# A change to a kernel

A Trainium2 kernel in raw Bass. Each change is traced through the code before it is run; then its result is given, and at the end why.

## The inputs

From the reference program:

~~~python
D_MODEL = 1024
BATCH = 1
SEQ = 1024
DEPTH = 1
D_MIX = D_MODEL
D_REC = D_MIX // 2
N_REC_BLOCKS = 8
REC_BLOCK = D_REC // N_REC_BLOCKS
CONV_WIDTH = 4
RGLRU_C = 8.0
D_ATT = D_MIX - D_REC
HEAD_DIM = 64
N_HEADS = D_ATT // HEAD_DIM
Q_BLOCK = 128
D_IN_PROJ = 2 * D_REC + 3 * D_ATT + N_HEADS
N_EXPERTS = 32
TOP_K = 4
D_EXPERT = D_MODEL
SWIGLU_LIMIT = 7.0
SWIGLU_ALPHA = 1.702
EXPERT_BLOCK = 128
EPS = 1e-6
kernel_name = "hybrid_rglru_fox_moe_layer"
_drawn_inputs = setup_inputs
def setup_inputs(seed: int = 0) -> dict:
    key = jax.random.key(seed)
    ks = jax.random.split(key, 24)
    f32 = jnp.float32
    L = DEPTH
    def nrm(k, shape, scale):
        return jax.random.normal(k, shape, f32) * scale
    a0 = jax.random.uniform(ks[9], (L, D_REC), f32, 0.9, 0.999)
    sig = a0 ** (1.0 / RGLRU_C)
    rg_lambda = jnp.log(sig) - jnp.log1p(-sig)
    return {
        "x": nrm(ks[0], (BATCH, SEQ, D_MODEL), 1.0),
        "ln1_w": 1.0 + nrm(ks[1], (L, D_MODEL), 0.02),
        "w_in": nrm(ks[2], (L, D_MODEL, D_IN_PROJ), D_MODEL ** -0.5),
        "conv_w": nrm(ks[3], (L, CONV_WIDTH, D_REC), CONV_WIDTH ** -0.5),
        "conv_b": nrm(ks[4], (L, D_REC), 0.02),
        "w_rg_a": nrm(ks[5], (L, N_REC_BLOCKS, REC_BLOCK, REC_BLOCK), REC_BLOCK ** -0.5),
        "b_rg_a": nrm(ks[6], (L, D_REC), 0.02),
        "w_rg_i": nrm(ks[7], (L, N_REC_BLOCKS, REC_BLOCK, REC_BLOCK), REC_BLOCK ** -0.5),
        "b_rg_i": nrm(ks[8], (L, D_REC), 0.02),
        "rg_lambda": rg_lambda,
        "b_forget": jax.random.uniform(ks[10], (L, N_HEADS), f32, 1.0, 4.0),
        "q_norm_w": 1.0 + nrm(ks[11], (L, HEAD_DIM), 0.02),
        "k_norm_w": 1.0 + nrm(ks[12], (L, HEAD_DIM), 0.02),
        "rec_out_norm_w": 1.0 + nrm(ks[13], (L, D_REC), 0.02),
        "attn_out_norm_w": 1.0 + nrm(ks[14], (L, D_ATT), 0.02),
        "w_out": nrm(ks[15], (L, D_MIX, D_MODEL), D_MIX ** -0.5),
        "ln2_w": 1.0 + nrm(ks[16], (L, D_MODEL), 0.02),
        "w_router": nrm(ks[17], (L, D_MODEL, N_EXPERTS), D_MODEL ** -0.5),
        "b_router": nrm(ks[18], (L, N_EXPERTS), 0.01),
        "w_gate_up": nrm(ks[19], (L, N_EXPERTS, D_MODEL, 2 * D_EXPERT), D_MODEL ** -0.5),
        "b_gate_up": nrm(ks[20], (L, N_EXPERTS, 2 * D_EXPERT), 0.02),
        "w_down": nrm(ks[21], (L, N_EXPERTS, D_EXPERT, D_MODEL), D_EXPERT ** -0.5),
        "b_down": nrm(ks[22], (L, N_EXPERTS, D_MODEL), 0.02),
    }
def setup_inputs(seed=0):
    import zlib
    import numpy as np
    out = dict(_drawn_inputs(seed))
    spreads = {}
    factors = {'b_rg_a': 4.714,
     'b_rg_i': 4.983,
     'q_norm_w': 2.759,
     'k_norm_w': 2.759,
     'b_gate_up': 6.825,
     'b_down': 7.832}
    for name, (base, spread) in spreads.items():
        noise = np.random.default_rng([zlib.crc32(name.encode()), seed]).standard_normal(out[name].shape)
        drawn = base * np.exp(spread * noise) if base else spread * noise
        out[name] = __import__('jax').numpy.asarray(drawn.astype(out[name].dtype))
    for name, factor in factors.items():
        out[name] = (out[name] * factor).astype(out[name].dtype)
    return out
~~~

## The kernel

This version passes the check below. Parts that the changes do not touch are left out, as marked.

~~~python
from contextlib import ExitStack
import concourse.bass as bass
from concourse import mybir
P = 128
D = 1024
S = 1024
T = S // P
KT = D // P
DR = 512
CT = DR // P
H, HD = 8, 64
TAPS = 4
# ... lines 13 to 18 left out
EPS = 1e-6
# ... lines 20 to 25 left out
KIB = 1024
# ... lines 27 to 30 left out
        self.eng, self.sem, self.n = eng, sem, 0
# ... lines 32 to 35 left out
def stage_a(nc, m, a):
    with ExitStack() as ctx:
        def at(name, shape, dt, off):
            return nc.alloc_sbuf_tensor_at("A_" + name, shape, dt, offset=m.base + off)
        def sem(name):
            m.done_sems.append(nc.alloc_semaphore(name="A_" + name))
            return m.done_sems[-1]
        def psum(name, shape):
            return ctx.enter_context(nc.psum_tensor("A_" + name, shape, F32))
# ... lines 45 to 62 left out
        square = at("square", [P, S], F32, o)
# ... lines 64 to 110 left out
        qk_s, sq_s, ms_mm, ms_s, rs_s, qkn_s = (sem(n) for n in ("qk_s", "sq_s", "ms_mm", "ms_s", "rs_s", "qkn_s"))
        tables, hi_s, mid_s, rest_s, rs_mm = (sem(n) for n in ("tables", "hi_s", "mid_s", "rest_s", "rs_mm"))
# ... lines 113 to 142 left out
        def _(pool):
# ... lines 144 to 152 left out
            for row, src in ((40, a.q_norm_w), (41, a.k_norm_w)):
                for half in range(2):
                    pool.dma_start(prm_rows[row:row + 1, half * HD:(half + 1) * HD], src).then_inc(prm_in, 16)
            pool.dma_start(bf[:], a.b_forget[0:1, :].to_broadcast([P, H])).then_inc(wf_in, 16)
# ... lines 157 to 189 left out
        def _(act):
            step = Chain(act, act_step)
            def split_hi(n):
                act.wait_ge(w_in_s[n % 3], 16 * (n // 3 + 1))
                if n < 16:
                    if n >= 2:
                        act.wait_ge(proj_s, n - 1)
                    act.activation(w_hi[n % 2][:], w_st[n % 3][:], ACT.Copy).then_inc(whi_s, 1)
                else:
                    if n == 16:
                        act.wait_ge(rec_s, CT)
                    act.activation(v_hi[:, :, (n - 16) * P:(n - 15) * P], w_st[n % 3][:], ACT.Copy).then_inc(whi_s, 1)
# ... lines 202 to 206 left out
            def root(t):
                act.wait_ge(rstd_pre, t + 1)
                act.activation(rstd[:, t:t + 1], ss[:, t:t + 1], ACT.Sqrt).then_inc(rstd_ok, 1)
            def h_part(g):
                half, k = g // KT, g % KT
                act.wait_ge(turned, g + 1)
                act.activation(h_hi[:, k, half * 512:(half + 1) * 512], p_g[g % 2][:, g // 2 % 2, :], ACT.Copy,
                               scale=ln1[:, k:k + 1]).then_inc(h_hi_s, 1)
# ... lines 215 to 231 left out
            def recur(c):
# ... lines 233 to 245 left out
                act.activation(rgate[:], rgate[:], ACT.Tanh, scale=decay_pos[:, c:c + 1]).then_inc(tanh_s, 1)
                act.activation(denom[:], decay[:], ACT.Square).then_inc(tanh_s, 1)
                act.wait_ge(var_s, c + 1)
                act.activation(denom[:], denom[:], ACT.Sqrt).then_inc(sqrt_s, 1)
            for n in range(16):
# ... lines 251 to 254 left out
                if n < 8 and n % 2 == 0:
# ... lines 256 to 258 left out
                    act.activation(u_pad[:, TAPS - 1:TAPS - 1 + S], pin, ACT.Copy).then_inc(u_s, 1)
                    if n == 0:
# ... lines 261 to 265 left out
                        act.activation(zexp[:, 0:CT], zabs[:, 0:CT], ACT.Exp, scale=-1.0).then_inc(lam_exp, 1)
# ... lines 267 to 274 left out
                else:
# ... lines 276 to 278 left out
                    act.activation(m.qk[:, j, :], pin, ACT.Copy).then_inc(qk_s, 1)
                    act.wait_ge(qk_s, j + 1)
                    act.activation(square[:], m.qk[:, j, :], ACT.Square).then_inc(sq_s, 1)
# ... lines 282 to 290 left out
                    if j == 1:
                        act.wait_ge(lam_abs, 2)
                        act.activation(zexp, zabs, ACT.Exp, scale=-1.0).then_inc(lam_exp, 1)
# ... lines 294 to 296 left out
                    elif j == 6:
                        act.wait_ge(rec_ms, 1)
                        act.activation(rec_rs[:], rec_rs[:], ACT.Sqrt).then_inc(rec_root, 1)
# ... lines 300 to 304 left out
            act.wait_ge(ms_s, 1)
            act.activation(rs[:], rs[:], ACT.Sqrt).then_inc(rs_s, 1)
            act.wait_ge(rs_s, 1)
            act.activation(rs_b[0:NR, :], rs[:], ACT.Copy).then_inc(hi_s, 1)
            act.wait_ge(rest_s, 1)
            act.activation(rs_b[32:32 + NR, :], rs[:], ACT.Copy).then_inc(mid_s, 1)
            act.wait_ge(c_zero, 1)
            act.wait_ge(c_s, 1)
            act.activation(m.c_b[0:H, :], c_row[:], ACT.Copy).then_inc(c_hi_s, 1)
            for t in range(T):
                act.wait_ge(v_mm, t + 1)
                act.activation(m.v[:, t, :], p_in[(t // 2) % 2][:, t % 2, :], ACT.Copy).then_inc(v_act, 1)
                if t == 0:
                    act.wait_ge(c_rest, 1)
                    act.activation(m.c_b[32:32 + H, :], c_row[:], ACT.Copy).then_inc(c_mid_s, 1)
        @block.vector
        def _(dve):
# ... lines 322 to 327 left out
            def log1p_exp(w, turn):
                e, one, diff, mask, log = (q[:, 0:w] for q in (zexp, zone, zdiff, zmask, zlog))
                dve.wait_ge(lam_exp, turn)
                dve.tensor_scalar(one, e, 1.0, None, ALU.add).then_inc(lam_one, 1)
                dve.wait_ge(lam_one, turn)
# ... lines 333 to 338 left out
                dve.wait_ge(lam_log, turn)
                step(dve.tensor_tensor(log, log, diff, ALU.mult))
                step(dve.tensor_tensor(log, log, mask, ALU.add))
            def mean(t):
                dve.wait_ge(squared, t + 1)
                step(dve.tensor_scalar(ss[:, t:t + 1], ss[:, t:t + 1], 1.0 / D, EPS, ALU.mult, ALU.add))
                dve.reciprocal(ss[:, t:t + 1], ss[:, t:t + 1]).then_inc(rstd_pre, 1)
# ... lines 346 to 381 left out
            def norm_qk(j):
                dve.wait_ge(rs_mm, j + 1)
# ... lines 384 to 386 left out
            def forget():
                dve.wait_ge(f_turned, 1)
                zz = z.rearrange("p (t h) -> p t h", h=H)
                dve.tensor_tensor(zz, p_g[1][:, 1, 0:T * H].rearrange("p (t h) -> p t h", h=H),
                                  bf[:].unsqueeze(1).to_broadcast([P, T, H]), ALU.add).then_inc(z_s, 1)
# ... lines 392 to 405 left out
            for n in range(16):
# ... lines 407 to 442 left out
                elif n == 13:
                    dve.wait_ge(rec_mm, 1)
                    step(dve.tensor_scalar(rec_rs[:], p_g[1][:].rearrange("p a b -> p (a b)"), EPS, None, ALU.add))
                    dve.reciprocal(rec_rs[:], rec_rs[:]).then_inc(rec_ms, 1)
# ... lines 447 to 457 left out
            dve.reciprocal(rs[:], rs[:]).then_inc(ms_s, 1)
# ... lines 459 to 473 left out
        def _(pe):
# ... lines 475 to 480 left out
            pe.transpose(p_g[1][:, 1, 0:50], prm_rows[0:50, :], m.ident[0:50, 0:50]).then_inc(prm_mm, 1)
            def turn(g):
                half, k = g // KT, g % KT
                pe.wait_ge(normed, 4 * half + 4)
                if g == 3:
                    pe.wait_ge(prm_s, 1)
                if g >= 4:
                    pe.wait_ge(h_lo_s, g - 3)
                for t in range(4):
                    ins = pe.transpose(p_g[g % 2][:, g // 2 % 2, t * P:(t + 1) * P],
                                       x_rows[:, 4 * half + t, k * P:(k + 1) * P], m.ident[:])
                ins.then_inc(turned, 1)
# ... lines 493 to 508 left out
            def mean_squares(j):
# ... lines 510 to 512 left out
                for g in range(QG):
                    ins = pe.matmul(p_g[0][32 * g:32 * g + NR, 0, 0:QW], m.head_cols[:, NR - 2 - 2 * j:2 * NR - 2 - 2 * j],
                                    square[:, g * QW:(g + 1) * QW], start=j == 0, stop=j == 2 * CT - 1)
                ins.then_inc(ms_mm, 1)
            def rec_squares():
                pe.wait_ge(rec_add, CT - 1)
                for half in range(2):
                    ins = pe.matmul(p_g[1][:, half, :], m.rec_ones[:], rec_all[:, half * 512:(half + 1) * 512],
                                    start=True, stop=True)
                ins.then_inc(rec_mm, 1)
            def spread_root(j):
# ... lines 524 to 531 left out
                ins.then_inc(rs_mm, 1)
            def gates(c):
# ... lines 534 to 539 left out
                for half in range(2):
                    for g, w in enumerate((wa, wi)):
                        for b in range(2):
                            r, o_ = slice(b * HD, (b + 1) * HD), (b + g) % 2 * HD
                            ins = pe.matmul(p_g[g][o_:o_ + HD, half, :], w[r, c, :],
                                            conv[c % 2][r, half * 512:(half + 1) * 512], start=True, stop=True)
                ins.then_inc(rg_mm, 1)
            for g in range(KT):
                turn(g)
            for k in range(KT):
                turn(KT + k)
# ... lines 551 to 568 left out
            for t in range(T):
                ins = pe.transpose(p_g[1][:, 1, t * H:(t + 1) * H], f_t[:, t * P:(t + 1) * P], m.ident[0:H, 0:H])
# ... lines 571 to 581 left out
            for t in range(T):
                ins = pe.transpose(p_g[1][0:H, t // 4, (t % 4) * P:(t % 4 + 1) * P], m.logf[:, t * H:(t + 1) * H],
                                   m.ident[:])
# ... lines 585 to 601 left out
def stage_b(nc, m, a):
    with ExitStack() as ctx:
        def at(name, shape, dt, off):
            return nc.alloc_sbuf_tensor_at("B_" + name, shape, dt, offset=m.base + off)
        def sem(name):
            return ctx.enter_context(nc.semaphore("B_" + name))
# ... lines 608 to 614 left out
        row_inv = at("row_inv", [P, T * H], F32, 202 * KIB + 512)
        probs_s = [at(f"probs_s{i}", [P, S // 2], F32, (160 + 2 * i) * KIB) for i in range(2)]
        square = at("square", [P, CT, 2 * P], F32, 196 * KIB)
        p_s = [ctx.enter_context(nc.psum_tensor(f"B_p_s{i}", [P, S], F32)) for i in range(2)]
        p_t = ctx.enter_context(nc.psum_tensor("B_p_t", [P, S], F32))
        p_o = [ctx.enter_context(nc.psum_tensor(f"B_p_o{i}", [P, DR], F32)) for i in range(2)]
# ... lines 621 to 627 stand in the diff
        NS = 4 * NU
        blocks = [(T - 1 - q, q) for q in range(T // 2)]
        def where(n):
            u, e = n // 4, n % 4
            return blocks[u // 4][e // 2], 2 * (u % 4) + e % 2
        def tile_of(n):
            u, e = n // 4, n % 4
            return (slim if e >= 2 else wide)[(2 * u + e % 2) % 3]
        def last_use(n):
            e, q = n % 4, 2 * (n // 4) + n % 2 - 3
            return None if q < 0 else 4 * (q // 2) + q % 2 + (2 if e >= 2 else 0)
        def turned_of(n):
            return (probs_s if n % 4 >= 2 else probs_t)[n % 2]
# ... lines 641 to 646 stand in the diff
            if h < 2:
                return [p_s[h][:, 0:512], p_s[h][:, 512:S]]
            return [p_t[:, 0:512], p_t[:, 512:S]] if h % 2 == 0 else [p_o[0][:], p_o[1][:]]
        block = ctx.enter_context(nc.Block())
        @block.sync
        def _(sp):
            for k in range(KT - 2):
                if k:
                    sp.wait_ge(wo_in, 16 * k)
                if k == 5:
                    sp.wait_ge(cs_mm, H)
                sp.dma_start(wo_raw[:, k, :], a.w_out[0, k * P:(k + 1) * P, :]).then_inc(wo_in, 16)
        @block.tensor
        def _(pe):
            def spread(h):
                if h >= 4:
                    if h - 2 in BY_DVE:
                        pe.wait_ge(cs_dve, BY_DVE[h - 2])
                    else:
                        pe.wait_ge(cs_act, BY_ACT[h - 2])
                for half, out in enumerate(spread_home(h)):
                    ins = pe.matmul(out, m.sel[:, h:h + 1].to_broadcast([3 * 32, P]),
                                    m.c_b[:, half * 512:(half + 1) * 512], start=True, stop=True)
                ins.then_inc(cs_mm, 1)
            def score_pair(n):
                i, h = where(n)
                L = P * (i + 1)
                if n:
                    pe.wait_ge(score_s, n)
                for c0 in range(0, L, 512):
                    c1 = min(c0 + 512, L)
                    for e in range(2):
                        r = slice(e * HD, (e + 1) * HD)
                        pe.matmul(p_s[e][:, c0:c1], m.qk[r, h // 2, i * P:(i + 1) * P],
                                  m.qk[r, CT + h // 2, c0:c1], start=True, stop=True)
                for e in range(2):
                    pe.matmul(p_s[e][:, L - P:L], m.ident_b[:], m.mask_b[:], start=False, stop=True,
# ... lines 684 to 714 stand in the diff
                                        turned_of(n + e)[:, b * P:(b + 1) * P], start=b == 0, stop=b == i,
                                        skip_group_check=True)
                ins.then_inc(pv_mm, 1)
            def sums(q):
# ... lines 719 to 726 stand in the diff
            pe.wait_ge(cs_dve, BY_DVE[0])
            pe.wait_ge(cs_act, BY_ACT[1])
            score_pair(0)
# ... lines 730 to 734 left out
            for u in range(NU):
                n = 4 * u
                if u + 1 < NU:
                    score_pair(n + 4)
# ... lines 739 to 750 stand in the diff
            sums(T // 2 - 1)
        @block.scalar
        def _(act):
            def key_rows(h):
                act.wait_ge(cs_mm, h + 1)
                for half, src in enumerate(spread_home(h)):
                    ins = act.activation(c_key[:, h, half * 512:(half + 1) * 512], src, ACT.Copy)
                ins.then_inc(cs_act, 1)
            def exps(n):
                L = P * (where(n)[0] + 1)
# ... lines 761 to 772 stand in the diff
                    act.wait_ge(sum_mm, q)
                for side in range(2):
                    act.activation(square[:, :, side * P:(side + 1) * P], m.att[:, :, rows_of(q, side)],
# ... lines 776 to 778 left out
            exps(0)
            exps(1)
            key_rows(5)
# ... lines 782 to 797 stand in the diff
                    act.activation(m.wo_hi[:, k, :], wo_raw[:, k, :], ACT.Copy).then_inc(wo_hi_s, 1)
                if u % 4 == 0 and u:
                    squares(u // 4 - 1)
            squares(T // 2 - 1)
        @block.vector
        def _(dve):
# ... lines 804 to 809 left out
            def subtract(n):
                i, h = where(n)
                L = P * (i + 1)
                dve.wait_ge(score_mm, n + 1)
                if n < 16:
                    if h in BY_DVE:
                        dve.wait_ge(cs_dve, BY_DVE[h])
# ... lines 817 to 823 stand in the diff
                dve.wait_ge(score_s, n + 1)
# ... lines 825 to 853 stand in the diff
            key_rows(4)
# ... lines 855 to 863 stand in the diff
                if u:
                    out_rows(u - 1, 1)
                keep_turned(n + 1)
# ... lines 867 to 874 stand in the diff
                    dve.tensor_tensor(m.wo_lo[:, k, :], wo_raw[:, k, :], f32(m.wo_hi[:, k, :]),
                                      ALU.subtract).then_inc(wo_lo_s, 1)
                if u % 4 == 1 and u > 4:
# ... lines 878 to 883 stand in the diff
            return nc.alloc_sbuf_tensor_at("C_" + name, shape, dt, offset=m.base + off)
        def sem(name):
            return ctx.enter_context(nc.semaphore("C_" + name))
# ... lines 887 to 891 left out
        br_row = at("br_row", [P, E_], F32, 61 * KIB)
        h2t = [at(f"h2t{i}", [P, KT, P], F32, (96 + 4 * i) * KIB) for i in range(2)]
        x2 = [at(f"x2{i}", [P, D], F32, (104 + 4 * i) * KIB) for i in range(2)]
# ... lines 895 to 908 stand in the diff
        h2_s, h2_mm, h2t_s, log_mm, log_s = (sem(n) for n in ("h2_s", "h2_mm", "h2t_s", "log_mm", "log_s"))
        sum_out = [sem(f"sum_out{i}") for i in range(2)]
        x2_out, h2_out = [sem(f"x2_out{i}") for i in range(2)], [sem(f"h2_out{i}") for i in range(2)]
# ... lines 912 to 914 left out
        def _(sp):
            for i in range(2):
                k = KT - 2 + i
                sp.dma_start(wo_raw[:, k, :], a.w_out[0, k * P:(k + 1) * P, :]).then_inc(wo_in[i], 16)
            sp.dma_start(ln2_row[:], a.ln2_w[0:1, :].to_broadcast([P, D])).then_inc(in_s, 16)
            sp.dma_start(w_router[:], a.w_router[0].rearrange("(k p) n -> p k n", p=P)).then_inc(in_s, 16)
            sp.dma_start(br_row[:], a.b_router[0:1, :].to_broadcast([P, E_])).then_inc(in_s, 16)
# ... lines 922 to 955 left out
            step(pool.memset(m.limit[:, 0:1], float(CHUNK)))
            pool.memset(m.ones_f[:], 1.0).then_inc(tables, 1)
        @block.scalar
# ... lines 959 to 965 stand in the diff
                act.wait_ge(wo_in[i], 16)
                act.activation(m.wo_hi[:, k, :], wo_raw[:, k, :], ACT.Copy).then_inc(wo_hi_s, 1)
            for g in range(2 * CT):
                c, half = g % CT, g // CT
                r = slice(half * 512, (half + 1) * 512)
                act.wait_ge(att_n, g + 1)
                act.activation(mix_hi[:, CT + c, r], m.att[:, c, r], ACT.Copy).then_inc(mix_hi_s, 1)
            for t in range(T):
# ... lines 974 to 982 left out
                act.activation(x2_rs[:, t:t + 1], x2_ss[:, t:t + 1], ACT.Sqrt).then_inc(x2_ok, 1)
# ... lines 984 to 986 left out
                act.activation(h2t[t % 2][:, 0:4, :].rearrange("p k n -> p (k n)"), p_m[0][:], ACT.Copy).then_inc(h2t_s, 1)
                act.activation(h2t[t % 2][:, 4:8, :].rearrange("p k n -> p (k n)"), p_m[1][:], ACT.Copy).then_inc(h2t_s, 1)
        @block.vector
        def _(dve):
            step = Chain(dve, dve_step)
# ... lines 992 to 1003 stand in the diff
                        dve.wait_ge(wo_hi_s, i + 1)
                        dve.tensor_tensor(m.wo_lo[:, k, :], wo_raw[:, k, :], f32(m.wo_hi[:, k, :]),
                                          ALU.subtract).then_inc(wo_lo_s, 1)
                for c in range(CT):
                    dve.wait_ge(mix_hi_s, CT + 4 * half + c + 1)
                    dve.tensor_tensor(mix_lo[:, CT + c, r], m.att[:, c, r], f32(mix_hi[:, CT + c, r]),
                                      ALU.subtract).then_inc(mix_lo_s, 1)
            dve.wait_ge(in_s, 48)
            def logits(t):
# ... lines 1013 to 1019 left out
                step(dve.tensor_tensor(m.picked[:, q, :], m.iota_e[:].unsqueeze(1).to_broadcast([P, TOPK, E_]),
                                       m.idx_f[:, q].unsqueeze(2).to_broadcast([P, TOPK, E_]), ALU.is_equal))
                step(dve.tensor_reduce(m.chosen[:, t, :], m.picked[:, q, :].rearrange("p k e -> p e k"), AX.X, ALU.add))
                step(dve.tensor_copy(m.chosen_b[:, t, :], m.chosen[:, t, :]))
            for t in range(T):
# ... lines 1025 to 1029 left out
                dve.tensor_tensor(x2[t % 2][:], p_o[t % 2][:], x_res[t % 2][:], ALU.add).then_inc(x2_s, 1)
                dve.wait_ge(x2_sq, t + 1)
                step(dve.tensor_scalar(x2_ss[:, t:t + 1], x2_ss[:, t:t + 1], 1.0 / D, EPS, ALU.mult, ALU.add))
                dve.reciprocal(x2_ss[:, t:t + 1], x2_ss[:, t:t + 1]).then_inc(x2_pre, 1)
# ... lines 1034 to 1043 left out
        def _(pe):
            def part(t, ks):
                r = slice(t * P, (t + 1) * P)
                for half in range(2):
                    w = slice(half * 512, (half + 1) * 512)
                    for k in ks:
                        if t == 0 and k < CT:
                            pe.wait_ge(mix_lo_s, k + 1)
                        o_ = p_o[t % 2][:, w]
# ... lines 1053 to 1060 left out
            def att_part(t):
                if t == 0:
                    pe.wait_ge(wo_lo_s, 2)
                pe.wait_ge(mix_lo_s, 3 * CT if t >= 4 else 2 * CT)
                part(t, range(CT, 2 * CT)).then_inc(out_mm, 1)
            def turn(t):
                pe.wait_ge(h2_s, t + 1)
                if t:
                    pe.wait_ge(h2t_s, 2 * t)
                for k in range(KT):
                    ins = pe.transpose(p_m[k // 4][:, (k % 4) * P:(k % 4 + 1) * P], h2[t % 2][:, k * P:(k + 1) * P],
                                       m.ident[:])
                ins.then_inc(h2_mm, 1)
            def route(t):
# ... lines 1075 to 1077 left out
                elif t == 0:
                    pe.wait_ge(in_s, 48)
                for k in range(KT):
# ... lines 1081 to 1086 stand in the diff
                elif t >= 2:
                    rec_part(t)
                att_part(t)
                if t:
                    turn(t - 1)
# ... lines 1092 to 1094 left out
            turn(T - 1)
            route(T - 1)
def stage_d(nc, m, a):
# ... lines 1098 to 1102 left out
    with ExitStack() as ctx:
        place = [16 * NSLOT * KIB]
        gaps = [(112 * KIB, 124 * KIB), (144 * KIB, 152 * KIB)]
        def at(name, shape, dt):
            n = 4
            for s_ in shape[1:]:
                n *= s_
            off = place[0]
            for lo, hi in gaps:
                if off < hi and off + n > lo:
                    off = hi
            place[0] = off + -(-n // 64) * 64
            assert place[0] <= 186 * KIB - 8 * KIB or off >= 181 * KIB or place[0] <= 180 * KIB
            return nc.alloc_sbuf_tensor_at("D_" + name, shape, dt, offset=m.base + off)
        def sem(name):
            return ctx.enter_context(nc.semaphore("D_" + name))
# ... lines 1119 to 1170 left out
        def _(act):
# ... lines 1172 to 1174 left out
            act.activation(m.bias[:], p_b[:, 0:24, :].rearrange("p j e -> p e j"), ACT.Copy).then_inc(bias_s, 1)
        @block.vector
        def _(dve):
            step = Chain(dve, dve_step)
            dve.tensor_tensor(ex[:], m.top8[:, :, 0:TOPK], m.top8[:, :, 0:1].to_broadcast([P, T, TOPK]),
# ... lines 1180 to 1182 left out
            step(dve.tensor_tensor(four[:], cnt[:].unsqueeze(1).to_broadcast([P, S // CHUNK, E_]),
                                   m.fulls[:].unsqueeze(2).to_broadcast([P, S // CHUNK, E_]), ALU.is_ge))
# ... lines 1185 to 1187 left out
            step(dve.tensor_tensor(over[:], rem[:].unsqueeze(1).to_broadcast([P, NV + 1, E_]),
                                   m.limit[:].unsqueeze(2).to_broadcast([P, NV + 1, E_]), ALU.is_gt))
# ... lines 1190 to 1213 left out
            step(dve.tensor_tensor(past_full[:], p_pos[:], full_rows[:].unsqueeze(1).to_broadcast([P, T, E_]), ALU.is_ge))
            step(dve.tensor_tensor(place_in[:], p_pos[:], base_full[:].unsqueeze(1).to_broadcast([P, T, E_]), ALU.add))
            step(dve.tensor_tensor(past_full[:], past_full[:], jump[:].unsqueeze(1).to_broadcast([P, T, E_]), ALU.mult))
            step(dve.tensor_tensor(place_in[:], place_in[:], past_full[:], ALU.add))
            step(dve.tensor_tensor(slot_of[:].rearrange("p (t k) e -> p t k e", k=TOPK),
                                   m.picked[:].rearrange("p (t k) e -> p t k e", k=TOPK),
                                   place_in[:].unsqueeze(2).to_broadcast([P, T, TOPK, E_]), ALU.mult))
# ... lines 1221 to 1226 left out
            for g in range(TK // GROUP):
                w = slice(GROUP * g, GROUP * (g + 1))
                dve.tensor_tensor(one_lo[:, w, :], m.iota_lo[:].unsqueeze(1).to_broadcast([P, GROUP, P]),
# ... lines 1230 to 1252 left out
        def _(pe):
# ... lines 1254 to 1267 left out
            pe.matmul(p_eid[0:1, :], eid[:], m.ident[:], start=True, stop=True).then_inc(eid_mm, 1)
# ... lines 1269 to 1284 left out
def stage_e(nc, m, a, fast):
# ... lines 1286 to 1300 left out
    with ExitStack() as ctx:
        def at(name, shape, dt, off):
            return nc.alloc_sbuf_tensor_at(tag + "_" + name, shape, dt, offset=m.base + off)
        def sem(name):
            return ctx.enter_context(nc.semaphore(tag + "_" + name))
# ... lines 1306 to 1332 left out
        p_g, p_u, p_d, p_t = ([ctx.enter_context(nc.psum_tensor(f"{tag}_{n}{i}", [P, 2, 256], F32)) for i in range(2)]
# ... lines 1334 to 1348 left out
        def blocks(w):
# ... lines 1350 to 1480 left out
        def _(act):
            def split_hi(c):
                act.activation(w_hi[c % RI][:], staged(c % NG), ACT.Copy, scale=SW).then_inc(hi_s, 1)
# ... lines 1484 to 1490 left out
            def y_part(i, j, nb):
# ... lines 1492 to 1495 left out
                for b in range(nb):
                    ins = act.activation(y_rows[:, b, j * CW:(j + 1) * CW], p_t[j % 2][:, b, :], ACT.Copy,
                                         scale=gates[:, b:b + 1])
# ... lines 1499 to 1546 left out
        def _(dve):
# ... lines 1548 to 1575 left out
            def run():
# ... lines 1577 to 1583 left out
                def body(i, w):
# ... lines 1585 to 1631 left out
                    if fast:
                        for g in range(2 * blocks(w)):
# ... lines 1634 to 1655 left out
        def _(pe):
            def turn_rows(i, g, w, free):
# ... lines 1658 to 1660 left out
                for q in range(4):
                    k = 4 * (g % 2) + q
                    ins = pe.transpose(p_t[g % 2][:, q // 2, (q % 2) * P:(q % 2 + 1) * P],
                                       rows[:, g // 2, k * P:(k + 1) * P], m.ident[:])
                ins.then_inc(x_mm, x_step(w))
            def turn_y(i, j, w):
                nb = blocks(w)
# ... lines 1668 to 1673 left out
                for b in range(nb):
                    for h in range(2):
                        ins = pe.transpose(p_t[j % 2][:, b, h * P:(h + 1) * P],
                                           y_t[:, 2 * j + h, b * P:(b + 1) * P], m.ident[:])
                ins.then_inc(y_mm, 1)
            n_items = count(pe)
            def run():
                for g in range(NP):
                    turn_rows(0, g, CHUNK, lambda: pe.wait_ge(x_out_s, g - 1) if g >= 2 else None)
                def body(i, w):
                    def split_chunk(c, banks):
                        for h in range(2):
                            for k in range(KT):
# ... lines 1687 to 1689 left out
                                pe.matmul(o_, wh, x_hi[:, k, 0:w], start=h == 0 and k == 0, stop=False,
                                          skip_group_check=True)
                                pe.matmul(o_, wh, x_lo[:, k, 0:w], start=False, stop=False, skip_group_check=True)
                                ins = pe.matmul(o_, wl, x_hi[:, k, 0:w], start=False, stop=k == KT - 1,
                                                skip_group_check=True)
                        ins.then_inc(gu_mm, 1)
                    def whole_chunk(c, banks, x, k0=0, k1=KT):
                        for h in range(2):
                            for k in range(k0, k1):
                                ins = pe.matmul(banks[:, h, 0:w], staged(c)[:, k, h * P:(h + 1) * P], x[:, k, 0:w],
                                                start=h == 0 and k == 0, stop=k == KT - 1, skip_group_check=True)
# ... lines 1701 to 1717 left out
                    for j in range(4):
# ... lines 1719 to 1722 left out
                        if j == 0:
# ... lines 1724 to 1730 left out
                            for g in range(2, 2 * blocks(w)):
                                turn_rows(i + 1, g, w, lambda: pe.wait_ge(x_out_s, NP * (i + 1) + g - 1))
                        elif j == 1:
# ... lines 1734 to 1761 left out
def build(nc, a, stages="ABCDEF"):
# ... lines 1763 to 1765 left out
    def at(name, shape, dt, off):
        return nc.alloc_sbuf_tensor_at(name, shape, dt, offset=m.base + off)
    m.qk = at("qk", [P, 2 * CT, S], F32, 64 * KIB)
# ... lines 1769 to 1775 stand in the diff
    m.ident = at("ident", [P, P], F32, o)
    m.ident_b = at("ident_b", [P, P], BF16, o + 512)
    m.head_cols = at("head_cols", [P, 8 * CT - 2], F32, o + 768)
    m.rec_ones = at("rec_ones", [P, P], F32, o + 1280)
# ... lines 1780 to 1819 left out
    m.row_sum = at("row_sum", [P, T * H], F32, o + 2304)
# ... lines 1821 to 1860 left out
~~~

## The check

Each version is built for the chip and then run in the instruction-level simulator with its race detector on. The run must end, and the outputs must be finite and agree with the reference within bounds. A version can fail by a data race, a semaphore race, a deadlock, NaN or inf, wrong values, a read of memory that it has not written, or a refusal by the build. The simulator fills memory that was never written with NaN and refuses most reads of bytes that still belong to an earlier tile.

## Change 1, to the kernel above

~~~diff
--- before.py
+++ after.py
@@ -621,7 +621,8 @@
         cs_mm, cs_dve, cs_act = sem("cs_mm"), sem("cs_dve"), sem("cs_act")
         score_mm, score_s, neg_s, exp_s = sem("score_mm"), sem("score_s"), sem("neg_s"), sem("exp_s")
         turn_mm, turn_act, turn_dve, pv_mm = sem("turn_mm"), sem("turn_act"), sem("turn_dve"), sem("pv_mm")
-        raw_s, wo_in, wo_hi_s, wo_lo_s = sem("raw_s"), sem("wo_in"), sem("wo_hi_s"), sem("wo_lo_s")
+        wo_in, wo_hi_s, wo_lo_s = sem("wo_in"), sem("wo_hi_s"), sem("wo_lo_s")
+        norm_act, norm_dve = sem("norm_act"), sem("norm_dve")
         inv_s, out_s, sq_s, sum_mm, ms_s = sem("inv_s"), sem("out_s"), sem("sq_s"), sem("sum_mm"), sem("ms_s")
         dve_step = sem("dve_step")
         NU = T // 2 * H // 2
@@ -641,6 +642,12 @@
         def rows_of(q, side):
             i = blocks[q][side]
             return slice(i * P, (i + 1) * P)
+        def out_at(side):
+            return 2 * P * side
+        def home_of(n):
+            return p_o[1] if n % 4 >= 2 else p_t
+        def turned_no(n):
+            return n - n % 4 + (1, 3, 2, 4)[n % 4]
         BY_DVE = {0: 1, 4: 2, 6: 3}
         BY_ACT = {1: 1, 2: 2, 3: 3, 5: 4, 7: 5}
         def spread_home(h):
@@ -684,31 +691,34 @@
                               skip_group_check=True).then_inc(score_mm, 1)
             def turn(n):
                 i, h = where(n)
-                pe.wait_ge(exp_s, n + 1)
-                if n:
-                    if (n - 1) % 2:
-                        pe.wait_ge(turn_dve, n // 2)
-                    else:
-                        pe.wait_ge(turn_act, (n + 1) // 2)
+                if n % 4:
+                    pe.wait_ge(norm_act, 3 * (n // 4) + n % 4)
                 else:
+                    pe.wait_ge(norm_dve, n // 4 + 1)
+                u, e = n // 4, n % 4
+                if e == 0 and u:
+                    pe.wait_ge(turn_dve, 2 * u - 1)
+                elif e == 1:
+                    pe.wait_ge(turn_act, 2 * u + 1)
+                elif e == 2 and u:
+                    pe.wait_ge(turn_dve, 2 * u)
+                elif e == 3:
+                    pe.wait_ge(turn_act, 2 * u + 2)
+                elif e == 0:
                     pe.wait_ge(cs_dve, BY_DVE[6])
+                else:
+                    pe.wait_ge(cs_act, BY_ACT[7])
                 for b in range(i + 1):
-                    ins = pe.transpose(p_t[:, b * P:(b + 1) * P], tile_of(n)[:, b * P:(b + 1) * P], m.ident[:])
+                    ins = pe.transpose(home_of(n)[:, b * P:(b + 1) * P], tile_of(n)[:, b * P:(b + 1) * P], m.ident[:])
                 ins.then_inc(turn_mm, 1)
             def weigh(u, side):
                 n, q = 4 * u + 2 * side, u // 4
                 i, h = where(n)
                 pe.wait_ge(turn_act, 2 * u + 1 + side)
                 pe.wait_ge(turn_dve, 2 * u + 1 + side)
-                pe.wait_ge(inv_s, u + 1)
                 if u:
                     pe.wait_ge(out_s, 2 * u - 1 + side)
-                elif side == 0:
-                    pe.wait_ge(cs_act, BY_ACT[7])
-                o = 2 * P * side
-                for e in range(2):
-                    pe.matmul(p_o[0][e * HD:(e + 1) * HD, o + P:o + 2 * P],
-                              row_inv[:, n + e:n + e + 1].to_broadcast([P, HD]), m.ident[:], start=True, stop=True)
+                o = out_at(side)
                 for b in range(i + 1):
                     for e in range(2):
                         ins = pe.matmul(p_o[0][e * HD:(e + 1) * HD, o:o + P], m.v[:, b, (h + e) * HD:(h + e + 1) * HD],
@@ -719,8 +729,10 @@
                 pe.wait_ge(sq_s, 2 * q + 2)
                 if q:
                     pe.wait_ge(ms_s, q)
-                for c in range(CT):
-                    ins = pe.matmul(p_o[1][:, 0:2 * P], m.rec_ones[:], square[:, c, :], start=c == 0, stop=c == CT - 1)
+                for side in range(2):
+                    for c in range(CT):
+                        ins = pe.matmul(p_o[0][:, P + side:P + side + 1], square[:, c, side * P:(side + 1) * P],
+                                        m.rec_ones[:, 0:1], start=c == 0, stop=c == CT - 1, skip_group_check=True)
                 ins.then_inc(sum_mm, 1)
             for h in range(4):
                 spread(h)
@@ -739,12 +751,12 @@
                 turn(n)
                 if u:
                     weigh(u - 1, 1)
+                turn(n + 2)
                 turn(n + 1)
                 if u + 1 < NU:
                     score_pair(n + 6)
-                turn(n + 2)
+                turn(n + 3)
                 weigh(u, 0)
-                turn(n + 3)
                 if u % 4 == 1 and u > 4:
                     sums(u // 4 - 1)
             weigh(NU - 1, 1)
@@ -761,12 +773,17 @@
                 act.wait_ge(neg_s, n + 1)
                 act.activation(tile_of(n)[:, 0:L], tile_of(n)[:, 0:L], ACT.Exp, bias=neg_top[:, n:n + 1],
                                accum_out=m.row_sum[:, n:n + 1]).then_inc(exp_s, 1)
+            def normal(n):
+                L = P * (where(n)[0] + 1)
+                act.wait_ge(inv_s, 2 * (n // 4) + 1 + n % 4 // 2)
+                act.activation(tile_of(n)[:, 0:L], tile_of(n)[:, 0:L], ACT.Copy, scale=row_inv[:, n:n + 1]
+                               ).then_inc(norm_act, 1)
             def keep_turned(n):
                 L = P * (where(n)[0] + 1)
-                act.wait_ge(turn_mm, n + 1)
+                act.wait_ge(turn_mm, turned_no(n))
                 if n >= 4:
                     act.wait_ge(pv_mm, 2 * (n // 4) - 1 + n % 4 // 2)
-                act.activation(turned_of(n)[:, 0:L], p_t[:, 0:L], ACT.Copy).then_inc(turn_act, 1)
+                act.activation(turned_of(n)[:, 0:L], home_of(n)[:, 0:L], ACT.Copy).then_inc(turn_act, 1)
             def squares(q):
                 act.wait_ge(out_s, 8 * q + 8)
                 if q:
@@ -782,16 +799,19 @@
             key_rows(7)
             exps(2)
             exps(3)
+            normal(1)
             for u in range(NU):
                 n = 4 * u
+                normal(n + 2)
+                normal(n + 3)
                 keep_turned(n)
+                keep_turned(n + 2)
                 if u + 1 < NU:
                     exps(n + 4)
                     exps(n + 5)
-                keep_turned(n + 2)
-                if u + 1 < NU:
                     exps(n + 6)
                     exps(n + 7)
+                    normal(n + 5)
                 if u % 2 and u // 2 < KT - 2:
                     k = u // 2
                     act.wait_ge(wo_in, 16 * (k + 1))
@@ -817,7 +837,7 @@
                     else:
                         dve.wait_ge(cs_act, BY_ACT[h])
                 if last_use(n) is not None:
-                    dve.wait_ge(turn_mm, last_use(n) + 1)
+                    dve.wait_ge(turn_mm, turned_no(last_use(n)))
                 dve.tensor_tensor_reduce(out=tile_of(n)[:, 0:L], in0=p_s[n % 2][:, 0:L], in1=c_key[:, h, 0:L],
                                          scale=1.0, scalar=-3.0e38, op0=ALU.subtract, op1=ALU.max,
                                          accum_out=top[:, n:n + 1]).then_inc(score_s, 1)
@@ -825,29 +845,28 @@
                 dve.tensor_scalar(neg_top[:, n:n + 1], top[:, n:n + 1], -1.0, None, ALU.mult).then_inc(neg_s, 1)
             def keep_turned(n):
                 L = P * (where(n)[0] + 1)
-                dve.wait_ge(turn_mm, n + 1)
+                dve.wait_ge(turn_mm, turned_no(n))
                 if n >= 4:
                     dve.wait_ge(pv_mm, 2 * (n // 4) - 1 + n % 4 // 2)
-                dve.tensor_copy(turned_of(n)[:, 0:L], p_t[:, 0:L]).then_inc(turn_dve, 1)
-            def inverse(u):
-                dve.wait_ge(exp_s, 4 * u + 4)
-                dve.reciprocal(row_inv[:, 4 * u:4 * u + 4], m.row_sum[:, 4 * u:4 * u + 4]).then_inc(inv_s, 1)
+                dve.tensor_copy(turned_of(n)[:, 0:L], home_of(n)[:, 0:L]).then_inc(turn_dve, 1)
+            def inverse(n):
+                dve.wait_ge(exp_s, n + 2)
+                dve.reciprocal(row_inv[:, n:n + 2], m.row_sum[:, n:n + 2]).then_inc(inv_s, 1)
+            def normal(n):
+                L = P * (where(n)[0] + 1)
+                dve.wait_ge(inv_s, 2 * (n // 4) + 1)
+                dve.tensor_scalar(tile_of(n)[:, 0:L], tile_of(n)[:, 0:L], row_inv[:, n:n + 1], None,
+                                  ALU.mult).then_inc(norm_dve, 1)
             def out_rows(u, side):
-                o = 2 * P * side
+                o = out_at(side)
                 dve.wait_ge(pv_mm, 2 * u + 1 + side)
-                dve.tensor_copy(m.att[:, u % 4, rows_of(u // 4, side)], p_o[0][:, o:o + P]).then_inc(raw_s, 1)
-                dve.wait_ge(raw_s, 2 * u + 1 + side)
-                dve.tensor_tensor(m.att[:, u % 4, rows_of(u // 4, side)], m.att[:, u % 4, rows_of(u // 4, side)],
-                                  p_o[0][:, o + P:o + 2 * P], ALU.mult).then_inc(out_s, 1)
+                dve.tensor_copy(m.att[:, u % 4, rows_of(u // 4, side)], p_o[0][:, o:o + P]).then_inc(out_s, 1)
             def mean(q):
                 dve.wait_ge(sum_mm, q + 1)
                 for side in range(2):
-                    ins = dve.tensor_scalar(m.att_ms[:, rows_of(q, side)], p_o[1][:, side * P:(side + 1) * P], EPS, None,
-                                            ALU.add)
+                    i = blocks[q][side]
+                    ins = dve.tensor_scalar(m.att_ms[:, i:i + 1], p_o[0][:, P + side:P + side + 1], EPS, None, ALU.add)
                 ins.then_inc(ms_s, 1)
-                dve.wait_ge(ms_s, q + 1)
-                for side in range(2):
-                    step(dve.reciprocal(m.att_ms[:, rows_of(q, side)], m.att_ms[:, rows_of(q, side)]))
             key_rows(0)
             subtract(0)
             subtract(1)
@@ -855,9 +874,11 @@
             subtract(2)
             subtract(3)
             key_rows(6)
+            inverse(0)
+            normal(0)
             for u in range(NU):
                 n = 4 * u
-                inverse(u)
+                inverse(n + 2)
                 if u + 1 < NU:
                     subtract(n + 4)
                     subtract(n + 5)
@@ -867,8 +888,10 @@
                 if u + 1 < NU:
                     subtract(n + 6)
                     subtract(n + 7)
+                    inverse(n + 4)
+                    normal(n + 4)
+                keep_turned(n + 3)
                 out_rows(u, 0)
-                keep_turned(n + 3)
                 if u % 2 and u // 2 < KT - 2:
                     k = u // 2
                     dve.wait_ge(wo_hi_s, k + 1)
@@ -878,6 +901,8 @@
                     mean(u // 4 - 1)
             out_rows(NU - 1, 1)
             mean(T // 2 - 1)
+            dve.wait_ge(ms_s, T // 2)
+            step(dve.reciprocal(m.att_ms[:], m.att_ms[:]))
 def stage_c(nc, m, a):
     with ExitStack() as ctx:
         def at(name, shape, dt, off):
@@ -895,14 +920,14 @@
         h2 = [at(f"h2{i}", [P, D], F32, (128 + 4 * i) * KIB) for i in range(2)]
         sm = at("sm", [P, 64], F32, 200 * KIB)
         x2_ss, x2_rs = (sm[:, 8 * i:8 * i + 8] for i in range(2))
-        att_rs = at("att_rs", [P, S], F32, 104 * KIB)
+        att_rs = at("att_rs", [P, T], F32, 104 * KIB)
         wo_raw = at("wo_raw", [P, KT, D], F32, 168 * KIB)
         att_w = m.prm[:, 46:50]
         p_m = [ctx.enter_context(nc.psum_tensor(f"C_p_m{i}", [P, 512], F32)) for i in range(2)]
         p_o = [ctx.enter_context(nc.psum_tensor(f"C_p_o{i}", [P, D], F32)) for i in range(2)]
         p_l = [ctx.enter_context(nc.psum_tensor(f"C_p_l{i}", [P, E_], F32)) for i in range(2)]
         in_s, x_in = sem("in_s"), [sem(f"x_in{i}") for i in range(2)]
-        att_ok, att_n = sem("att_ok"), sem("att_n")
+        att_ok, att_n, rs_mm = sem("att_ok"), sem("att_n"), sem("rs_mm")
         wo_in, wo_hi_s, wo_lo_s = [sem(f"wo_in{i}") for i in range(2)], sem("wo_hi_s"), sem("wo_lo_s")
         mix_hi_s, mix_lo_s = sem("mix_hi_s"), sem("mix_lo_s")
         out_mm, x2_s, x2_sq, x2_pre, x2_ok = (sem(n) for n in ("out_mm", "x2_s", "x2_sq", "x2_pre", "x2_ok"))
@@ -959,7 +984,8 @@
         def _(act):
             for g in range(CT):
                 act.activation(mix_hi[:, g, :], m.rec[:, g, :], ACT.Copy).then_inc(mix_hi_s, 1)
-            act.activation(att_rs[:], m.att_ms[:], ACT.Sqrt).then_inc(att_ok, 1)
+                if g == 1:
+                    act.activation(att_rs[:], m.att_ms[:], ACT.Sqrt).then_inc(att_ok, 1)
             act.wait_ge(att_ok, 1)
             for i in range(2):
                 k = KT - 2 + i
@@ -992,12 +1018,12 @@
             for c in range(CT):
                 dve.wait_ge(mix_hi_s, c + 1)
                 dve.tensor_tensor(mix_lo[:, c, :], m.rec[:, c, :], f32(mix_hi[:, c, :]), ALU.subtract).then_inc(mix_lo_s, 1)
-            dve.wait_ge(att_ok, 1)
             for half in range(2):
                 r = slice(half * 512, (half + 1) * 512)
+                dve.wait_ge(rs_mm, half + 1)
                 for c in range(CT):
                     dve.scalar_tensor_tensor(out=m.att[:, c, r], in0=m.att[:, c, r], scalar=att_w[:, c:c + 1],
-                                             in1=att_rs[:, r], op0=ALU.mult, op1=ALU.mult).then_inc(att_n, 1)
+                                             in1=p_m[half][:], op0=ALU.mult, op1=ALU.mult).then_inc(att_n, 1)
                 if half == 0:
                     for i in range(2):
                         k = KT - 2 + i
@@ -1081,6 +1107,12 @@
                     ins = pe.matmul(p_l[t % 2][:], h2t[t % 2][:, k, :], w_router[:, k, :], start=k == 0, stop=k == KT - 1)
                 ins.then_inc(log_mm, 1)
             rec_part(0)
+            pe.wait_ge(att_ok, 1)
+            for t in range(T):
+                ins = pe.matmul(p_m[t // 4][:, t % 4 * P:(t % 4 + 1) * P], att_rs[:, t:t + 1].to_broadcast([P, P]), m.ident[:],
+                                start=True, stop=True)
+                if t % 4 == 3:
+                    ins.then_inc(rs_mm, 1)
             for t in range(T):
                 if t == 0:
                     rec_part(1)
@@ -1769,7 +1801,7 @@
     m.v = at("v", [P, T, DR], F32, 96 * KIB)
     m.rec = at("rec", [P, CT, S], F32, 112 * KIB)
     m.att = at("att", [P, CT, S], F32, 32 * KIB)
-    m.att_ms = at("att_ms", [P, S], F32, 164 * KIB)
+    m.att_ms = at("att_ms", [P, T], F32, 164 * KIB)
     m.wo_hi = at("wo_hi", [P, KT, D], F32R, 136 * KIB)
     m.wo_lo = at("wo_lo", [P, KT, D], F32R, 168 * KIB)
     o = 204 * KIB
~~~

### Trace

1. The diff, in order.
 - Semaphores: `raw_s` goes; `norm_act`, `norm_dve` arrive.
 - Helpers: `out_at`, `home_of` (p_t for e=0,1; p_o[1] for e=2,3), `turned_no` (turn order 0,2,1,3).
 - PE `turn`: waits on norm semaphores and on the evacuation of the shared home. `weigh` loses the inverse matmuls, the `inv_s` wait and the `cs_act` wait. `sums` writes columns P and P+1 of p_o[0].
 - ACT: `normal(n)` for e=1,2,3; new order. DVE: `inverse` per pair, `normal` for e=0, single-copy `out_rows`, `mean` into [P,T].
 - Stage C: `att_rs` [P,T], eight broadcast matmuls into p_m, `scalar_tensor_tensor` reading p_m. `m.att_ms` shrinks to [P,T].

2. `turned_no`: u=0 gives n=0→1, n=1→3, n=2→2, n=3→4. PE issues turn(n), turn(n+2), turn(n+1), turn(n+3), each with one `turn_mm` increment. The counts agree; at u=15, n=60..63 give 61, 63, 62, 64.

3. `home_of` sizes. Wide blocks have i=7..4, so L reaches 1024, and p_t is [P,1024]. Slim blocks have i=0..3, so L≤512, and p_o[1] is [P,512]. Each transpose writes 128 columns inside one bank. The sizes fit.

4. `norm_act` counts. ACT order: normal(1), then at u: normal(n+2), normal(n+3), ..., normal(n+5). Sequence 1,2,3,5,6,7,... For n=1 `3*0+1`=1, n=2 gives 2, n=3 gives 3, n=5 gives 4. These match. `norm_dve`: normal(0) gives 1, normal(4) gives 2, and PE waits n//4+1. Match.

5. `inv_s` counts. DVE order: inverse(0), inverse(2), inverse(4), inverse(6): 1,2,3,4. ACT waits `2*(n//4)+1+n%4//2`: n=1→1, n=2→2, n=5→3. DVE's normal(4) waits 3. `inverse(n)` waits exp_s≥n+2, and exps run in order 0..63. `row_inv` columns are distinct per n, so nothing rewrites them.

6. PE home release. ACT keeps n, n+2; DVE keeps n+1 (in the loop after `out_rows(u-1, 1)`) and n+3. turn(4), u=1, e=0: p_t was last filled by turn(1), evacuated by DVE's first keep, and `turn_dve` ≥1 = 2u-1. turn(1): after ACT's keep(0), `turn_act`≥1. turn(6): home p_o[1] held turn(3), DVE's second keep, `turn_dve`≥2=2u. turn(3): ACT's second keep(2), ≥2. Right. At u=0, e=0 waits cs_dve BY_DVE[6]=3 (spread home p_t, head 6), and e=2 falls to `else`: cs_act≥5 (head 7, p_o). Because e==2 and u==0 skips `elif e == 2 and u`, then e==3 no, e==0 no, so else. Good.

7. p_o[0] first use: weigh(0,0) follows turn(2) on PE, which waited cs_act≥5; head 7's p_o[0] read is over by then. The removed wait is covered. `weigh` for u≥1 waits out_s 2u-1+side: weigh(1,0) needs 2? It gives 1 = out_rows(0,0). The out_s order on DVE is (0,0), (0,1), (1,0), so 1 means (0,0) and weigh(1,1) needs 2. Right.

8. Bank sharing in p_o[0]: PE writes side 1 while DVE reads side 0 in the same bank? weigh(u,0) is issued before out_rows(u-1,1) has ended? Its wait is out_s≥2u-1, which covers (u-1,0) only; DVE's out_rows(u-1,1) waits pv_mm 2u and may run while weigh(u,0) writes columns 0:128. The skill page on PSUM says a same bank × quadrant access by two engines collides. DVE issues out_rows(u-1,1), keep_turned(n+1) in order; weigh(u,0) waits turn_dve≥2u+1, i.e. keep(n+1), which follows out_rows(u-1,1) on the same strict FIFO queue. It orders. For weigh(u,1) against out_rows(u,0): it waits turn_dve≥2u+2, keep(n+3). The new order places `keep_turned(n+3)` before `out_rows(u, 0)`, where the old code placed out_rows first. So after keep(n+3) fires, DVE runs out_rows(u,0) reading p_o[0] columns 0:128 while weigh(u,1) may write columns 256:384 of that bank. Does another wait cover it?

9. weigh(u,1) waits: turn_act≥2u+2, turn_dve≥2u+2, out_s≥2u (for u≥1), which means out_rows(u-1,1). None names out_rows(u,0), the (2u+1)th. PE reaches it at trip u+1 after score_pair(n+8-4=n+4) and turn(n+4). turn(n+4) waits norm_dve≥u+2 and turn_dve≥2(u+1)-1=2u+1. score_pair(n+4) comes first in trip u+1 and is score_pair(4(u+1)+4)=n+8; it waits score_s≥n+8. DVE does subtract(n+6), subtract(n+7) before keep(n+3): score_s reaches n+8 there, earlier than out_rows(u,0). norm_dve u+2 is normal(n+4), also before keep(n+3). So no wait passes out_rows(u,0).

10. Concrete at u=0. DVE: ..., subtract(6), subtract(7), inverse(4), normal(4), keep_turned(3), out_rows(0,0). PE, trip 1: score_pair(8) needs score_s≥8; turn(4) needs norm_dve≥2, turn_dve≥1; weigh(0,1) needs turn_act≥2 and turn_dve≥2. All can hold once keep(3) ends. Meanwhile out_rows(0,0) waits pv_mm≥1 from weigh(0,0), which PE issued before. Nothing orders weigh(0,1)'s writes of p_o[0] columns 256:384 against out_rows(0,0)'s read of columns 0:128, same 2 KiB bank, all partitions.

11. Is it timed apart? DVE's copy of 128 columns follows keep(3) directly; PE's transposes for turn(4), eight of them, run first if norm_dve let them earlier than keep(3). PE's weigh(0,1) with i=0 is two matmuls. At u=0 turn(4) can already be done, so weigh starts as turn_dve reaches 2, just as the copy starts. An overlap is likely. At u=15, weigh(15,1) follows directly on turn(63) and keep(63), with out_rows(15,0) next on DVE: the same race with no other work between.

12. `sums`: start=True in column P of p_o[0] clears the bank's bits; weigh groups are complete, and later ones begin with start. sums(u//4-1) after weigh(u,0), before weigh(u,1), with DVE possibly in out_rows(u,0): the same bank again, also unordered; its waits are sq_s and ms_s of older blocks.

13. Stage C: att_ok comes from ACT after g==1; PE waits it, p_m is first used by `turn(0)` after att_part. turn(0) waits h2_s, downstream of all mixing of half 0; for p_m[1], att_part(0) waits mix_lo_s 2*CT only, so p_m[1] may be rewritten by turn(0) while half 1 still reads. DVE issues all of half 1's att_n before the x2 loop that precedes h2_s, so it closes. The DVE operand has one PSUM input, legal.

14. Deadlock check: keep(3) on DVE needs turn_mm≥4, turn(3) on PE, which follows score_pair(6) needing score_s≥6; DVE supplies subtract(5) before. ACT keep(0), keep(2) precede exps(4); turn(2) needs normal(2), earlier. No cycle is seen.

15. Weighing: values and counts agree; the one fault is the lost order between out_rows(u,0) and weigh(u,1) on p_o[0]'s bank, as steps 9 to 12 found. The forecast is a PSUM bank conflict reported as a race.

Verdict before the run: it fails with a data race (chance of passing: 13 in 100).

### Result

The version failed with a data race.

~~~text
PsumBankConflict: PSUM bank conflict (core 0): DVE READ(B_p_o0) and the earlier PE WRITE(B_p_o0) both use PSUM bank 6, partitions 0-31, and nothing orders them: the earlier instruction is PE instruction #1272 and engine DVE is only synchronized with PE instructions through #1257.
Prior Instruction I-2339 :  PE Matmult wait:S[B_turn_dve]>=2 out=[dt.float32@B_p_o0_set+256:[[512, 64], [1, 128]]] in=[dt.float32@B_probs_s0_2211_set:[[512, 128], [1, 128]], dt.float32@v_50_set:[[4096, 128], [1, 64]]] start_tensor_calc=True stop_tensor_calc=True tile_size=(128, 64) tile_position=(0, 0) 
Current Instruction I-3711 : DVE TensorCopy wait:S[B_pv_mm]>=1 out=[dt.float32@att_52_set+896:[[4096, 128], [1, 128]]] in=[dt.float32@B_p_o0_set:[[512, 128], [1, 128]]]  update:S[B_out_s]++1
~~~

## Trying a fix

Steps 9 to 12 found it: #1272 is `weigh(0, 1)` at column 256, I-3711 is `out_rows(0, 0)`, both in bank 6. The same gap lies between `sums` and `out_rows(u, 0)`, and between `mean` and `weigh(u, 1)`. PE must wait on `out_s` and `ms_s`.

~~~diff
--- before.py
+++ after.py
@@ -717,6 +717,8 @@
                 pe.wait_ge(turn_act, 2 * u + 1 + side)
                 pe.wait_ge(turn_dve, 2 * u + 1 + side)
-                if u:
-                    pe.wait_ge(out_s, 2 * u - 1 + side)
+                if n:
+                    pe.wait_ge(out_s, 2 * u + side)
+                if side and u % 4 == 1 and u > 4:
+                    pe.wait_ge(ms_s, u // 4)
                 o = out_at(side)
                 for b in range(i + 1):
@@ -759,4 +761,5 @@
                 weigh(u, 0)
                 if u % 4 == 1 and u > 4:
+                    pe.wait_ge(out_s, 2 * u + 1)
                     sums(u // 4 - 1)
             weigh(NU - 1, 1)
~~~

Each write of `p_o[0]` by `weigh` now follows the preceding `out_rows`; `sums` follows `out_rows(u, 0)`, and `weigh(u, 1)` follows `mean` at u=5, 9, 13, where `ms_s` reaches 1, 2, 3. The awaited DVE work needs only matmuls issued earlier on PE, so no cycle appears. The last `sums` is ordered through `squares`, which waits for `out_s` 32. The remaining risk is a second fault in stage C, hidden so far. Chance of passing: 83 in 100.

The patched version passed the check.

The run confirms that the patched order passes the check; the patched version was not run on a chip. It cures the fault and gives up the overlap of `weigh(u, 1)` with `out_rows(u, 0)`. The waits for `sums` and `mean` follow from the code, but no run tested them alone. The forecast's "needs only matmuls issued earlier on PE" is false: DVE also waits for ACT through `exp_s` and `wo_hi_s`. On side 0 the raised `out_s` count adds no order: the `turn_dve` wait already covered `out_rows(u - 1, 1)`, as step 8 found. The increments of `sq_s`, on which the order of the last `sums` rests, stand in left-out lines.

## Why change 1 failed

Before the change, `out_rows(u, 0)` stood ahead of `keep_turned(n + 3)` on DVE, so the `turn_dve` wait in `weigh(u, 1)` covered that read too.

The deciding rule is in the message and in the Trainium skill's page on PSUM: engines must be ordered by bank and quadrant, even at disjoint columns. That page measured TensorE writes against VectorE reads giving wrong data and an error, so on a chip the copy can read wrong data when the two overlap.

The trace in hindsight. The verdict was right. Steps 8 to 10 decided it: the swapped lines, the missing `out_s` count and the exact u=0 pair.

Step 11 is false: "weigh(15,1) follows directly on turn(63)". PE issues `weigh(15, 0)` between them. Its "just as the copy starts" rests on turn(4) being done by then; the copy's wait `pv_mm >= 1` is already met in that case, since PE runs `weigh(0, 0)` before turn(4). Its overlap estimate was a guess, and the verdict did not need it.

Step 12's second fault, `sums` writing `p_o[0]` while `out_rows(u, 0)` may read it, is real by the code, but the check stopped before it. The trace missed a third: `mean` reads the same bank with nothing holding back `weigh(u, 1)` of the next trip. The patched version orders both. Step 15's "the one fault" is therefore false, and step 9's "score_pair(n+8-4=n+4)" is a slip that the same step corrects to n+8. Step 13's "p_m is first used by `turn(0)`" is false as well: the new broadcast matmuls that raise `rs_mm` write `p_m` before it.

To carry over. When a change moves a PSUM access behind the increment that used to cover it on its engine's queue, or into another bank, recount the waits that order it against every other engine's access to that bank and quadrant, even at other columns.
